# A change to a kernel

A Trainium2 kernel in raw Bass. Each change is traced through the code before it is run; then its result is given, and at the end why.

## The inputs

From the reference program:

~~~python
D_MODEL = 1024
BATCH = 1
SEQ = 2048
DEPTH = 1
GRID_W = 64
CTX_LEN = 256
D_MIX = D_MODEL
D_CONF = D_MIX // 4
D_SC = D_MIX // 4
GLA_HEADS = 4
GLA_DK = D_MIX // 4 // GLA_HEADS
GLA_DV = D_MIX // 2 // GLA_HEADS
GLA_RANK = 16
GLA_TAU = 16.0
GLA_CHUNK = 32
CONF_K = 31
SC_K = 3
N_EXPERTS = 16
EC_FACTOR = 2
D_EXPERT = D_MODEL
EPS = 1e-6
CONF_IN = 2 * D_CONF
GLA_QK = GLA_HEADS * GLA_DK
GLA_V = GLA_HEADS * GLA_DV
SC_IN = 3 * D_SC
OFF_Q = CONF_IN
OFF_K = OFF_Q + GLA_QK
OFF_V = OFF_K + GLA_QK
OFF_AF = OFF_V + GLA_V
OFF_AB = OFF_AF + GLA_RANK
OFF_R = OFF_AB + GLA_RANK
OFF_SC = OFF_R + GLA_V
D_IN = OFF_SC + SC_IN
SPLITS = [OFF_Q, OFF_K, OFF_V, OFF_AF, OFF_AB, OFF_R, OFF_SC]
kernel_name = 'hybrid_conformer_gla_shortconv_ec_moe_dit'
_drawn_inputs = setup_inputs
def setup_inputs(seed: int = 0) -> dict:
    key = jax.random.key(seed)
    ks = jax.random.split(key, 32)
    f32 = jnp.float32
    nrm = lambda k, shape, scale: jax.random.normal(k, shape, f32) * scale
    L = DEPTH
    return {
        'x': nrm(ks[0], (BATCH, SEQ, D_MODEL), 1.0),
        'c': nrm(ks[1], (BATCH, D_MODEL), 1.0),
        'ctx': nrm(ks[2], (BATCH, CTX_LEN, D_MODEL), 1.0),
        'c_ctx': nrm(ks[3], (D_MODEL,), 1.0),
        'ada_w': nrm(ks[4], (L, D_MODEL, 6 * D_MODEL), 0.5 * D_MODEL ** -0.5),
        'ada_b': nrm(ks[5], (L, 6 * D_MODEL), 0.02),
        'norm1_w': 1.0 + nrm(ks[6], (L, D_MODEL), 0.02),
        'norm2_w': 1.0 + nrm(ks[7], (L, D_MODEL), 0.02),
        'w_in': nrm(ks[8], (L, D_MODEL, D_IN), D_MODEL ** -0.5),
        'conf_dw_w': nrm(ks[9], (L, CONF_K, D_CONF), CONF_K ** -0.5),
        'conf_dw_b': nrm(ks[10], (L, D_CONF), 0.02),
        'conf_ln_w': 1.0 + nrm(ks[11], (L, D_CONF), 0.02),
        'conf_ln_b': nrm(ks[12], (L, D_CONF), 0.02),
        'gla_wa_f': nrm(ks[13], (L, GLA_RANK, GLA_QK), GLA_RANK ** -0.5),
        'gla_ba_f': nrm(ks[14], (L, GLA_QK), 0.02),
        'gla_wa_b': nrm(ks[15], (L, GLA_RANK, GLA_QK), GLA_RANK ** -0.5),
        'gla_ba_b': nrm(ks[16], (L, GLA_QK), 0.02),
        'gla_gn_w': 1.0 + nrm(ks[17], (L, GLA_V), 0.02),
        'sc_w': nrm(ks[18], (L, SC_K, D_SC), SC_K ** -0.5),
        'sc_b': nrm(ks[19], (L, D_SC), 0.02),
        'w_out': nrm(ks[20], (L, D_MIX, D_MODEL), D_MIX ** -0.5),
        'router_w': nrm(ks[21], (L, D_MODEL, N_EXPERTS), D_MODEL ** -0.5),
        'exp_w1': nrm(ks[22], (L, N_EXPERTS, D_MODEL, D_EXPERT), D_MODEL ** -0.5),
        'exp_w3': nrm(ks[23], (L, N_EXPERTS, D_MODEL, D_EXPERT), D_MODEL ** -0.5),
        'exp_w2': nrm(ks[24], (L, N_EXPERTS, D_EXPERT, D_MODEL), D_EXPERT ** -0.5),
        'final_norm_w': 1.0 + nrm(ks[25], (D_MODEL,), 0.02),
    }
def setup_inputs(seed=0):
    import zlib
    import numpy as np
    out = dict(_drawn_inputs(seed))
    spreads = {}
    factors = {'ctx': 6.679,
     'c_ctx': 8.0,
     'norm1_w': 6.098,
     'norm2_w': 23.129,
     'conf_dw_b': 64.0,
     'conf_ln_w': 200.0,
     'conf_ln_b': 200.0,
     'gla_wa_f': 3.759,
     'gla_ba_f': 64.0,
     'gla_wa_b': 2.969,
     'gla_ba_b': 64.0,
     'gla_gn_w': 64.0,
     'sc_b': 64.0,
     'final_norm_w': 22.204}
    for name, (base, spread) in spreads.items():
        noise = np.random.default_rng([zlib.crc32(name.encode()), seed]).standard_normal(out[name].shape)
        drawn = base * np.exp(spread * noise) if base else spread * noise
        out[name] = __import__('jax').numpy.asarray(drawn.astype(out[name].dtype))
    for name, factor in factors.items():
        out[name] = (out[name] * factor).astype(out[name].dtype)
    return out
~~~

## The kernel

This version passes the check below. Parts that the changes do not touch are left out, as marked.

~~~python
import math
from contextlib import ExitStack
import concourse.bass as bass
from concourse import mybir
F32 = mybir.dt.float32
F32R = mybir.dt.float32r
BF16 = mybir.dt.bfloat16
F16 = mybir.dt.float16
I32 = mybir.dt.int32
U32 = mybir.dt.uint32
ALU = mybir.AluOpType
ACT = mybir.ActivationFunctionType
AX = mybir.AxisListType
P = 128
D = 1024
KD = D // P
L = 2048
# ... lines 18 to 25 left out
HEADS = 4
# ... lines 27 to 36 left out
NB = 512
# ... lines 38 to 47 left out
    def sb(name, shape, dt=F32):
        return stack.enter_context(nc.sbuf_tensor(name, shape, dt))
# ... lines 50 to 59 left out
def rsqrt(nc, link, y, x, t):
    link(nc.vector.tensor_scalar(y.bitcast(I32), x.bitcast(I32), 1, None, ALU.logical_shift_right))
    link(nc.vector.tensor_scalar(y.bitcast(I32), y.bitcast(I32), -1.0, float(0x5F3759DF), ALU.mult, ALU.add))
    for _ in range(3):
        link(nc.vector.tensor_tensor(t, y, y, ALU.mult))
        link(nc.vector.scalar_tensor_tensor(t, t, -0.5, x, ALU.mult, ALU.mult))
        link(nc.vector.scalar_tensor_tensor(y, t, 1.5, y, ALU.add, ALU.mult))
def phase_project(nc, v, sem, block, low, top, tail):
# ... lines 68 to 144 left out
    with ExitStack() as st:
        sb, _ = alloc(nc, st)
        zbuf, acc = sb("zbuf", [P, L]), sb("acc", [P, L])
        zone = nc.sbuf_base
        kd, qd, vt = sb("kd", [P, NB]), sb("qd", [P, NB]), sb("vt", [P, NB])
# ... lines 150 to 156 stand in the diff
        fac_k, fac_q = sb("fac_k", [P, NB // P, 2]), sb("fac_q", [P, NB // P, 2])
        one = sb("one", [P, 1])
        wraw = sb("wraw", [P, KD, P])
        gap = sb("gap", [P, 8])
# ... lines 161 to 163 left out
        v.state = [nc.alloc_sbuf_tensor_at(f"state{g}", [P, NPAIR, DV], F32, offset=top + g * NPAIR * DV * 4)
# ... lines 165 to 188 left out
        S = {n: sem("b_" + n) for n in (
            "w_loaded", "w_hi_ready", "w_lo_ready", "multiplied", "act_read", "gate_ready", "z_ready", "tap_added",
            "conv_stored", "cleared", "filled", "cut", "mask_ready", "wab_loaded0", "wab_loaded1", "a_loaded",
            "k_loaded", "q_loaded", "v_loaded",
            "logits_ready", "head_exps", "head_products", "v_turned",
            "k_turned", "v_read", "k_read", "updated", "u_read", "forward_ready", "u_stored", "q4p_stored", "scores_ready",
            "early_copied", "late_copied", "masked", "outputs_ready", "o_read", "o_stored", "rows_loaded",
# ... lines 196 to 204 left out
        v.done = {"multiplied": (S["multiplied"], NU), "act_read": (S["act_read"], act_reads(NU - 1)),
                  "z_ready": (S["z_ready"], dve_reads(NU - 1)), "o_stored": (S["o_stored"], 16 * 4 * HEADS),
                  "q4p_stored": (S["q4p_stored"], 16 * 4 * HEADS), "conv_stored": (S["conv_stored"], 32),
                  "rows_stored": (S["rows_stored"], 32), "u_read": (S["u_read"], NJ), "forward_ready": (S["forward_ready"], forward_steps(NJ - 1)),
                  "a_ready": (S["head_products"], through(PRODUCTS, NJ - 1, "a")),
      "k_read": (S["k_read"], NJ), "o_read": (S["o_read"], 4 * HEADS),
                  "logits_ready": (S["logits_ready"], NJ)}
        for r in range(1, 9):
            v.done[f"area{r}"] = (S["multiplied"], LAST + r)
# ... lines 214 to 216 left out
        def wait(eng, s, value):
            if value > 0:
                eng.wait_ge(S[s], value)
# ... lines 220 to 261 left out
        def back_step(dve, g, k):
# ... lines 263 to 265 left out
            nc.vector.scalar_tensor_tensor(v.state[g][B, c, :], v.state[g][B, c + 1, :], v.pair_decay[B, g, c:c + 1],
                                           v.state[g][B, c, :], ALU.mult, ALU.add).then_inc(backward[g], 1)
        @block.sync
        def _(sp):
# ... lines 270 to 275 left out
            def gate_weights(h):
                if h >= 2:
                    sp.wait_ge(S["logits_ready"], 5 * (h - 1))
                for f, (wa, ba) in enumerate(((v.gla_wa_f, v.gla_ba_f), (v.gla_wa_b, v.gla_ba_b))):
                    d = slice(f * DK, (f + 1) * DK)
                    sp.dma_start(wab[f * RANK:(f + 1) * RANK, h % 2, d], wa[0, :, h * DK:(h + 1) * DK]
                                 ).then_inc(S[f"wab_loaded{h % 2}"], 16)
                    sp.dma_start(wab[32:33, h % 2, d], ba[0:1, h * DK:(h + 1) * DK]
                                 ).then_inc(S[f"wab_loaded{h % 2}"], 16)
            def part_loads(j):
# ... lines 286 to 292 stand in the diff
                if p == 0:
                    wait_stored(sp, max(tile_at[OFF_K + P * (h // 2)], tile_at[V_OF[h]]))
                elif p == 1:
                    wait_stored(sp, tile_at[OFF_Q + P * (h // 2)])
                wait(sp, "logits_ready", j)
                sp.dma_start(af[0:32, 0:w], v.uT[OFF_A:OFF_A + 32, o:o + w]).then_inc(S["a_loaded"], 16)
# ... lines 299 to 312 left out
            def part_stores(j):
                h, p = parts[j]
                np_ = span(j)[1] // P
                sp.wait_ge(S["u_read"], j + 1)
                sp.wait_ge(S["forward_ready"], forward_steps(j))
# ... lines 318 to 321 left out
                if lat(j):
                    sp.wait_ge(S["o_read"], lat_before(j) + 1)
# ... lines 324 to 363 left out
            sp.wait_ge(S["cleared"], 1)
# ... lines 365 to 374 left out
            for u in range(NSLOT):
# ... lines 376 to 391 left out
                if u == conv_stop[1]:
# ... lines 393 to 396 left out
                    for g in range(HEADS):
                        sp.dma_start(v.state[g][F, 1:NSTEP + 1, :], v.upd[g, F, 1:NSTEP + 1, :]).then_inc(state_loaded[g], 16)
                        sp.dma_start(v.state[g][B, 1:NPAIR, :], v.upd[g, B, 1:NPAIR, :]).then_inc(state_loaded[g], 16)
                tail.sync_ahead(sp, u - LAST)
        @block.gpsimd
        def _(pool):
# ... lines 403 to 409 left out
            def query_store(j):
                h, p = parts[j]
                if lat(j):
                    wait_products(pool, j, "q4p")
                    pool.dma_start(v.prep[h, :, (p - 1) * NB:p * NB], q4[:, :]).then_inc(S["q4p_stored"], 16)
            pool.memset(v.ident[:, :], 0.0).then_inc(S["constants_set"], 1)
            pool.memset(v.epsc[:, :], EPS).then_inc(S["constants_set"], 1)
            pool.memset(one[:, :], 1.0).then_inc(S["constants_set"], 1)
            pool.memset(swide[:, :, :], 0.0).then_inc(S["constants_set"], 1)
            pool.wait_ge(S["constants_set"], 4)
            pool.affine_select(out=v.ident[:, :], in_=v.ident[:, :], compare_op=ALU.not_equal, fill=1.0,
# ... lines 421 to 428 stand in the diff
            pool.memset(fac_q[:, :, :], 1.0).then_inc(S["filled"], 1)
            pool.memset(m_up[:, :], 1.0).then_inc(S["filled"], 1)
            pool.wait_ge(S["filled"], 5)
# ... lines 432 to 441 left out
        def _(act):
# ... lines 443 to 467 left out
            def logs(j):
# ... lines 469 to 476 left out
                nc.scalar.activation(ke[:, 0:w], ke[:, 0:w], ACT.Ln, bias=1.0).then_inc(S["head_exps"], 1)
# ... lines 478 to 483 left out
            def exps(j):
# ... lines 485 to 504 left out
                nc.scalar.activation(q1[:, :], dm[:, :], ACT.Exp, bias=lnq[:, :], scale=1.0 / TAU).then_inc(S["head_exps"], 1)
                wait_exps(act, j, "q1_decay")
                nc.scalar.activation(dm[:, :], dm[:, :], ACT.Exp, scale=-1.0 / TAU).then_inc(S["head_exps"], 1)
                nc.scalar.activation(bs[:, :], bs[:, :], ACT.Exp, bias=lnq[:, :], scale=1.0 / TAU).then_inc(S["head_exps"], 1)
            def key_rows(j):
# ... lines 510 to 512 left out
                nc.scalar.activation(ktok[:, 0:np_, :], bvk[:, 0:np_ * P], ACT.Copy).then_inc(S["k_read"], 1)
# ... lines 514 to 519 left out
            def update(j):
# ... lines 521 to 523 left out
                nc.scalar.activation(ust[B, 0:np_, :], bu[B, 0:np_ * P], ACT.Copy).then_inc(S["u_read"], 1)
            def outputs(j):
# ... lines 526 to 528 left out
                nc.scalar.activation(ost[:, :], bsf[:, :], ACT.Copy).then_inc(S["o_read"], 1)
# ... lines 530 to 534 left out
            def root(g):
                c = slice(2 * g, 2 * g + 2)
                act.wait_ge(S["squares_ready"], 2 * g + 2)
                nc.scalar.activation(msq[:, c], ssq[:, c], ACT.Ln, bias=v.epsc[:, :], scale=1.0 / D
# ... lines 539 to 551 left out
            def modulate(n):
# ... lines 553 to 556 left out
                nc.scalar.activation(hf[n % 4][:, :], tpb[n % 4][:, 0:2 * P], ACT.Identity,
                                     bias=v.shift1[:, s, k:k + 1], scale=v.scale1[:, s, k:k + 1]
# ... lines 559 to 605 left out
        def _(dve):
# ... lines 607 to 620 left out
            def deferred(d):
# ... lines 622 to 634 left out
                nc.vector.scalar_tensor_tensor(to, xb[d % 5][:, :], col, to, ALU.mult, ALU.add).then_inc(S["piece_added"], 1)
# ... lines 636 to 638 left out
            def rows():
                dve.wait_ge(S["rows_loaded"], 48)
                dve.wait_ge(S["mods_turned"], 1)
                nc.vector.tensor_tensor(m16[:, :], bsf[0:16, 0:P], a16[:, :], ALU.add).then_inc(S["rows_ready"], 1)
                nc.vector.tensor_tensor(m8, bsf[0:8, P:2 * P], a8, ALU.add).then_inc(S["rows_link"], 1)
                dve.wait_ge(S["rows_link"], 1)
                nc.vector.scalar_tensor_tensor(m8, m8, 1.0, n8, ALU.add, ALU.mult).then_inc(S["rows_ready"], 1)
            def masks(j):
# ... lines 647 to 652 left out
                nc.vector.scalar_tensor_tensor(pt[:, :, :], v.ident[:, :].unsqueeze(1).to_broadcast(wide), 1.0, pt[:, :, :],
                                               ALU.add, ALU.mult).then_inc(S["masked"], 1)
            def decays(j):
# ... lines 656 to 663 left out
                nc.vector.tensor_tensor_scan(bs[F, 0:w], begin[F, 0:w], ke[F, 0:w], 0.0, ALU.mult, ALU.add)
                nc.vector.tensor_tensor_scan(bs[B, 0:w][:, ::-1], begin[B, 0:w], ke[B, 0:w][:, ::-1], 0.0,
                                             ALU.mult, ALU.add).then_inc(S["head_products"], 1)
# ... lines 667 to 677 left out
                nc.vector.tensor_tensor(gsum[:, 0:np_], end2[:, :, 0], end2[:, :, 1], ALU.add).then_inc(S["head_products"], 1)
# ... lines 679 to 709 left out
            def forward(j):
# ... lines 711 to 716 left out
                for t in range(nf):
                    wait(dve, "forward_ready", n + t)
                    if c0 + t == 0:
                        nc.vector.tensor_copy(ust[F, 0, :], bu[F, 0:P]).then_inc(S["forward_ready"], 1)
                    else:
                        of = t - 1 if t else (1 if c0 == 2 else 3)
                        nc.vector.scalar_tensor_tensor(ust[F, t, :], ust[F, of, :], v.pair_decay[F, h, c0 + t:c0 + t + 1],
                                                       bu[F, t * P:(t + 1) * P], ALU.mult, ALU.add
                                                       ).then_inc(S["forward_ready"], 1)
            def tap(ch, k):
# ... lines 727 to 730 left out
                if k == 0:
                    dve.wait_ge(S["z_ready"], 4 * (ch + 1))
                    wait(dve, "conv_stored", 16 * ch)
                    nc.vector.tensor_scalar(acc[:, :], zbuf[:, :], wcol, v.vcol[:, R_DWB + ch:R_DWB + ch + 1],
                                            ALU.mult, ALU.add).then_inc(S["tap_added"], 1)
# ... lines 736 to 738 left out
                nc.vector.scalar_tensor_tensor(a3[:, :, lo:hi], z3[:, :, lo + s:hi + s], wcol,
                                               a3[:, :, lo:hi], ALU.mult, ALU.add).then_inc(S["tap_added"], 1)
# ... lines 741 to 754 left out
            link(nc.vector.tensor_scalar(st2, st1, 1.0, None, ALU.add))
# ... lines 756 to 773 left out
            link(nc.vector.tensor_tensor(modt, bvk[:, 0:32].rearrange("p (j s) -> p s j", s=2),
                                         v.vcol[:, R_AB:R_AB + 16].unsqueeze(1).to_broadcast([P, 2, 16]), ALU.add))
            link(nc.vector.tensor_copy(v.shift1[:, :, :], modt[:, :, 0:8]))
            nc.vector.scalar_tensor_tensor(v.scale1[:, :, :], modt[:, :, 8:16], 1.0,
                                           v.vcol[:, R_N1:R_N1 + 8].unsqueeze(1).to_broadcast([P, 2, 8]),
                                           ALU.add, ALU.mult).then_inc(S["mod_ready"], 1)
# ... lines 780 to 785 left out
            done = [0, 0]
            for u in range(NSLOT):
# ... lines 788 to 796 left out
                for ch in range(2):
                    if conv_start[ch] <= u < conv_stop[ch]:
                        upto = -(-CONF_K * (u + 1 - conv_start[ch]) // (conv_stop[ch] - conv_start[ch]))
                        for k in range(done[ch], upto):
                            tap(ch, k)
                        done[ch] = upto
# ... lines 803 to 821 left out
            assert done == [CONF_K, CONF_K]
        @block.tensor
        def _(pe):
# ... lines 825 to 877 left out
            def logits(j):
# ... lines 879 to 884 left out
                nc.tensor.matmul(zb[:, 0:w], wab[:, h % 2, :], af[:, 0:w], start=True, stop=True
# ... lines 886 to 890 left out
            def scores(j):
# ... lines 892 to 894 left out
                wait(pe, "o_read", n)
# ... lines 896 to 909 left out
            def update(j):
                pe.wait_ge(S["k_read"], j + 1)
                pe.wait_ge(S["v_read"], j + 1)
                wait(pe, "u_read", j)
                if j:
                    pe.wait_ge(S["forward_ready"], forward_steps(j - 1))
# ... lines 916 to 937 left out
            for u in range(NSLOT):
# ... lines 939 to 946 left out
                if u - 1 in begins:
# ... lines 948 to 950 left out
                    wait(pe, "k_read", j)
# ... lines 952 to 966 left out
def tail_stage(nc, v, sem, low, high):
    NBK, TILES = L // NB, NB // P
    HALF = D // 2
    NQ = 2 * NT
    def cols(t):
        return slice((t % TILES) * P, (t % TILES + 1) * P)
# ... lines 973 to 979 left out
    if True:
# ... lines 981 to 995 left out
        qp = [take(f"qp{i}", [P, NB]) for i in range(2)]
        sq, rs = [take(f"sq{i}", [P, NB]) for i in range(2)], [take(f"rs{i}", [P, NB]) for i in range(2)]
        ones = take("ones", [P, P])
        sr = [take(f"sr{i}", [P, NB]) for i in range(2)]
# ... lines 1000 to 1007 left out
        def gates_of(i):
            return (sr_first if i < HEADS else sr)[i % 2]
        def short_of(m):
# ... lines 1011 to 1017 stand in the diff
            "mods_loaded", "router_loaded", "x_loaded0", "x_loaded1",
            "cat_hi_ready", "cat_lo_ready", "y_ready", "y_read", "x2_ready", "row_squares", "row_log", "row_root",
# ... lines 1020 to 1025 stand in the diff
        def stages_done(eng, r):
            for s, n in v.stage_done[r]:
                eng.wait_ge(s, n)
        def wait(eng, s, value):
            if value > 0:
                eng.wait_ge(S[s], value)
# ... lines 1032 to 1034 left out
        def block_in(sp, n):
            if n >= 2:
                sp.wait_ge(S["cat_lo_ready"], TILES * (n - 1))
            if n == 1:
                sp.wait_ge(S["gated"], HEADS)
                sp.wait_ge(S["short_ready"], 2)
            wait(sp, "centred", n)
            for ch in range(2):
                sp.dma_start(cat[n % 2][:, ch, :], v.accT[ch * P:(ch + 1) * P, n * NB:(n + 1) * NB]
                             ).then_inc(S["conv_loaded"], 16)
            for h in range(HEADS):
                wait(sp, "added", HEADS * (n - 1) + h + 1)
# ... lines 1047 to 1057 stand in the diff
        def short_in(sp, m):
            n, ch = divmod(m, 2)
            wait(sp, "short_ready", m)
            lo, hi = max(0, n * NB - 1), min(L, (n + 1) * NB + 1)
            to = lo - (n * NB - 1)
            for j in range(3):
                r = OFF_SC + j * DCONF + ch * P
                sp.dma_start(short_of(m)[:, j, to:to + hi - lo], v.uT[r:r + P, LC + lo:LC + hi]
                             ).then_inc(S["short_loaded"], 16)
        def sync_ahead(sp, r):
# ... lines 1068 to 1075 stand in the diff
            if r == 4:
# ... lines 1077 to 1103 stand in the diff
                gate_in(sp, HEADS * n + 2)
                gate_in(sp, HEADS * n + 3)
            sp.wait_ge(S["recycled"], 1)
            sp.wait_ge(S["gated"], HEADS * NBK)
# ... lines 1108 to 1112 left out
        def pool_ahead(pool, r):
            if r == 0:
                done(pool, "logits_ready")
                pool.memset(ones[:, :], 1.0).then_inc(S["ones_set"], 1)
            if r in (4, 6):
                done(pool, f"area{r}")
# ... lines 1119 to 1121 left out
        def pool_body(pool):
# ... lines 1123 to 1131 left out
            done(pool, "multiplied")
# ... lines 1133 to 1151 left out
        def pe_mean(pe, n):
            pe.wait_ge(S["conv_loaded"], 32 * (n + 1))
            wait(pe, "log_ready", 5 * (n - 1) + 1)
            for ch in range(2):
                last = nc.tensor.matmul(bm[:, :], ones[:, :], cat[n % 2][:, ch, :], start=(ch == 0), stop=(ch == 1))
            last.then_inc(S["mean_ready"], 1)
        def pe_spread(pe, n):
            pe.wait_ge(S["centred"], n + 1)
            for ch in range(2):
                pe.wait_ge(S["squares_ready"], 6 * n + ch + 1)
                nc.tensor.matmul(bm[:, :], ones[:, :], sq[ch][:, :], start=(ch == 0), stop=(ch == 1)
                                 ).then_inc(S["squares_summed"], 1)
        def pe_inter(pe, i):
            n, h = divmod(i, HEADS)
# ... lines 1166 to 1182 stand in the diff
                pe_mean(pe, n)
            if k < 4:
                pe_inter(pe, HEADS * n + k)
            if k == 1:
                pe_spread(pe, n)
            if 2 <= k < 6:
# ... lines 1189 to 1198 stand in the diff
                if half == 0:
                    pe.wait_ge(S["cat_lo_ready"], t + 1)
                wait(pe, "y_read", q - 2)
                c = slice(half * HALF, (half + 1) * HALF)
# ... lines 1203 to 1208 left out
            def turn(t, b):
# ... lines 1210 to 1213 left out
                for j in range(4):
                    k = 4 * b + j
                    last = nc.tensor.transpose((bi if apart else bt)[:, j * P:(j + 1) * P],
                                               h2[t % 2][:, k * P:(k + 1) * P], v.ident[:, :])
                last.then_inc(S["turned"], 1)
            def route(t):
                pe.wait_ge(S["turn_read"], 2 * t + 2)
                if t == 0:
                    pe.wait_ge(S["router_loaded"], 16)
                wait(pe, "exp_ready", t)
                for k in range(KD):
                    last = nc.tensor.matmul(bl[:, 0:NE], h2t[:, k, :], rw[:, k, :], start=(k == 0), stop=(k == KD - 1))
# ... lines 1226 to 1233 stand in the diff
                    multiply(q)
                if q % 2 and 0 <= (q - 5) // 2 < NT:
                    route((q - 5) // 2)
# ... lines 1237 to 1240 left out
                for n, k in mixing(q):
                    pe_mix(pe, n, k)
# ... lines 1243 to 1257 left out
        def w_high(act, k):
            act.wait_ge(S[f"w_loaded{k // 4}"], 16)
            nc.scalar.activation(wo_hi[k // 4][:, k % 4, :], raw[k // 4][:, k % 4, :], ACT.Copy).then_inc(S["w_hi_ready"], 1)
        def act_square(act, n, s):
            wait(act, "squares_summed", 6 * n + s - 1)
            if s < 2:
                act.wait_ge(S["centred"], n + 1)
            else:
                act.wait_ge(S["added"], HEADS * n + s - 1)
            nc.scalar.activation(sq[s % 2][:, :], cat[n % 2][:, s, :], ACT.Square).then_inc(S["squares_ready"], 1)
        def act_root(act, n, r):
# ... lines 1269 to 1275 stand in the diff
        def act_silu(act, n):
            act.wait_ge(S["scaled"], 5 * n + 1)
            for ch in range(2):
                z = cat[n % 2][:, ch, :]
                nc.scalar.activation(z, z, ACT.Silu, bias=v.vcol[:, R_LNB + ch:R_LNB + ch + 1],
                                     scale=v.vcol[:, R_LNW + ch:R_LNW + ch + 1]).then_inc(S["silu_ready"], 1)
            nc.scalar.preload_act_table_set("natural_log_exp_and_others")
        def act_mix(act, n, k):
            if k == 1:
                act_square(act, n, 0)
                act_square(act, n, 1)
            if 2 <= k < 6:
                act_square(act, n, k)
            if 2 <= k < 7:
                act_root(act, n, k - 2)
            if k == 6:
                act_silu(act, n)
# ... lines 1293 to 1303 stand in the diff
                if t % TILES == 0:
                    n = t // TILES
                    act.wait_ge(S["gated"], HEADS * (n + 1))
                    act.wait_ge(S["silu_ready"], 2 * (n + 1))
                    act.wait_ge(S["short_ready"], 2 * (n + 1))
                nc.scalar.activation(ct_hi[t % 2][:, :, :], cat[t // TILES % 2][:, :, cols(t)], ACT.Copy
                                     ).then_inc(S["cat_hi_ready"], 1)
            def row_root(t):
# ... lines 1312 to 1316 left out
                nc.scalar.activation(lns[:, c], ssq[:, c], ACT.Ln, bias=v.epsc[:, :], scale=1.0 / D
# ... lines 1318 to 1320 left out
            def turned(t, b):
# ... lines 1322 to 1324 left out
                nc.scalar.activation(h2t[:, 4 * b:4 * b + 4, :], (bi if apart else bt)[:, :].rearrange(
                    "p (k c) -> p k c", c=P), ACT.Copy).then_inc(S["turn_read"], 1)
            def expo(t):
# ... lines 1328 to 1339 stand in the diff
                if q % 2 == 0 and 0 <= (q - 4) // 2 < NT:
                    turned((q - 4) // 2, 0)
                if q % 2 and 0 <= (q - 5) // 2 < NT:
# ... lines 1343 to 1345 left out
                for n, k in mixing(q):
                    act_mix(act, n, k)
# ... lines 1348 to 1353 left out
        def w_low(dve, k):
            dve.wait_ge(S["w_hi_ready"], k + 1)
            nc.vector.tensor_tensor(wo_lo[k // 4][:, k % 4, :], raw[k // 4][:, k % 4, :], wo_hi[k // 4][:, k % 4, :],
                                    ALU.subtract).then_inc(S["w_lo_ready"], 1)
        def dve_centre(dve, n):
            dve.wait_ge(S["mean_ready"], n + 1)
            z = cat[n % 2][:, 0:2, :]
            nc.vector.scalar_tensor_tensor(z, bm[:, :].unsqueeze(1).to_broadcast([P, 2, NB]), -1.0 / DCONF, z,
                                           ALU.mult, ALU.add).then_inc(S["centred"], 1)
        def dve_add(dve, i):
            n, h = divmod(i, HEADS)
# ... lines 1365 to 1371 stand in the diff
            nc.vector.tensor_tensor(z, z, rs[5 * n % 2][:, :].unsqueeze(1).to_broadcast([P, 2, NB]), ALU.mult
                                    ).then_inc(S["scaled"], 1)
        def dve_gate(dve, i):
            n, h = divmod(i, HEADS)
            r = 5 * n + 1 + h
            o = cat[n % 2][:, 2 + h, :]
            dve.wait_ge(S["root_ready"], r + 1)
            nc.vector.scalar_tensor_tensor(o, o, v.vcol[:, R_GN + h:R_GN + h + 1], rs[r % 2][:, :], ALU.mult, ALU.mult
                                           ).then_inc(S["scaled"], 1)
            dve.wait_ge(S["scaled"], r + 1)
            dve.wait_ge(S[f"gate_loaded{i % 2}"], 16 * (i // 2 + 1))
            nc.vector.tensor_tensor(o, o, gates_of(i)[:, :], ALU.mult).then_inc(S["gated"], 1)
# ... lines 1384 to 1388 left out
        def dve_short(dve, m):
            n, ch = divmod(m, 2)
            lo, hi = (1 if n == 0 else 0), (NB + 1 if n == NBK - 1 else NB + 2)
            z, y = short_of(m)[:, 2, :], cat[n % 2][:, 6 + ch, :]
            def w(t):
                return v.vcol[:, R_SCW + 2 * t + ch:R_SCW + 2 * t + ch + 1]
            dve.wait_ge(S["short_loaded"], 48 * (m + 1))
            if n >= 2:
                dve.wait_ge(S["cat_lo_ready"], TILES * (n - 1))
            dve_short_link(dve, nc.vector.tensor_tensor(z[:, lo:hi], z[:, lo:hi], short_of(m)[:, 1, lo:hi], ALU.mult))
            dve_short_link(dve, nc.vector.tensor_scalar(y, z[:, 1:NB + 1], w(1), v.vcol[:, R_SCB + ch:R_SCB + ch + 1],
                                               ALU.mult, ALU.add))
            dve_short_link(dve, nc.vector.scalar_tensor_tensor(y[:, lo:], z[:, lo:NB], w(0), y[:, lo:], ALU.mult, ALU.add))
            dve_short_link(dve, nc.vector.scalar_tensor_tensor(y[:, :hi - 2], z[:, 2:hi], w(2), y[:, :hi - 2],
                                                      ALU.mult, ALU.add))
            nc.vector.tensor_tensor(y, y, short_of(m)[:, 0, 1:NB + 1], ALU.mult).then_inc(S["short_ready"], 1)
        def dve_mix(dve, n, k):
            i = HEADS * n
            if k == 1:
                dve_centre(dve, n)
            if 1 <= k < 5:
                dve_add(dve, i + k - 1)
            if k == 2:
                dve_short(dve, 2 * n)
            if k == 3:
                dve_scale_conv(dve, n)
            if 4 <= k < 7:
                dve_gate(dve, i + k - 4)
            if k == 5:
                dve_short(dve, 2 * n + 1)
# ... lines 1419 to 1429 stand in the diff
                nc.vector.tensor_tensor(ct_lo[t % 2][:, :, :], cat[t // TILES % 2][:, :, cols(t)], ct_hi[t % 2][:, :, :],
                                        ALU.subtract).then_inc(S["cat_lo_ready"], 1)
            def result(q):
# ... lines 1433 to 1445 left out
                nc.vector.tensor_tensor(xt[t % 2][:, c], xt[t % 2][:, c], y, ALU.add).then_inc(S["x2_ready"], 1)
            def normal(t):
# ... lines 1448 to 1451 left out
                nc.vector.tensor_tensor(h2[t % 2][:, :], h2[t % 2][:, :], mb[:, 1, :], ALU.add).then_inc(S["h2_ready"], 1)
            def soft_max(t):
                dve.wait_ge(S["logits_ready"], t + 1)
                nc.vector.tensor_reduce(nmax[:, t:t + 1], bl[:, 0:NE], AX.X, ALU.max, negate=True
                                        ).then_inc(S["max_ready"], 1)
            def normalise(t):
                dve.wait_ge(S["exp_ready"], t + 1)
                nc.vector.reciprocal(erec[:, t:t + 1], esum[:, t:t + 1]).then_inc(S["soft_link"], 1)
# ... lines 1460 to 1470 stand in the diff
                if q % 2 == 0 and 0 <= (q - 6) // 2 < NT:
                    soft_max((q - 6) // 2)
                if q % 2 and 0 <= (q - 7) // 2 < NT:
                    normalise((q - 7) // 2)
                for n, k in mixing(q):
                    dve_mix(dve, n, k)
# ... lines 1477 to 1494 left out
def route_stage(nc, v, sem, low, high):
# ... lines 1496 to 1509 left out
    if True:
# ... lines 1511 to 1517 left out
        onesb, before, far = (take(n, [P, P], BF16, 2) for n in ("onesb", "before", "far"))
# ... lines 1519 to 1538 left out
        S = {n: sem("r_" + n) for n in (
            "apart_ready", "row_ready", "quarter_ready", "steps_made", "mask8_ready", "scan_set", "steps_set", "lanes_ready",
            "before_ready", "far_ready", "same_ready",
            "aff_turned", "aff_stored", "silu_ready", "bias_loaded", "parts_counted", "counts_summed", "thr_spread", "thr_turned",
            "masks_ready", "scans_ready", "above_ranked", "ties_ranked", "above_read", "hot_low_ready", "low_weighted",
            "tokens_placed", "hot_high_ready", "blocks_ready", "found_ready", "list_ready", "gate_ready",
# ... lines 1545 to 1616 left out
        def emit(block):
# ... lines 1618 to 1670 left out
            def _(act):
                act.wait_ge(S["lanes_ready"], 1)
                act.wait_ge(S["row_ready"], 2)
                nc.scalar.activation(pick[:, :, :], lanes[:, :, :], ACT.Abs, bias=row16[:, 0:1]
                                     ).then_inc(S["pick_far"], 1)
                act.wait_ge(S["pick_far"], 1)
                nc.scalar.activation(pick[:, :, :], pick[:, :, :], ACT.Relu, bias=1.0, scale=-1.0
# ... lines 1678 to 1687 left out
            def _(dve):
# ... lines 1689 to 1697 left out
                for i in range(ROUNDS):
                    tried = cand[:, :] if i else steps_of[:, 0, :]
                    dve.wait_ge(S["steps_made"], i + 2)
                    for j in range(3):
                        nc.vector.tensor_scalar(over[:, j, :], afft[:, :], tried[:, j + 1:j + 2].bitcast(F32), None,
                                                ALU.is_ge, ALU.add, accum_out=part_count[:, j:j + 1]
# ... lines 1704 to 1710 left out
                    if i < EXACT:
                        link(nc.vector.tensor_scalar(cand[:, :], base[:, :], inc[:, 0:1], None, ALU.add))
                    else:
                        link(nc.vector.tensor_scalar(step[:, :], inc[:, 0:1], 0.0, None, ALU.add))
# ... lines 1715 to 1724 left out
                for i, (src, cum) in enumerate(((above, cum_above), (eq, cum_eq))):
                    dve.wait_ge(S["masks_ready"], i + 1)
                    nc.vector.tensor_tensor_scan(flat(cum[:, :, :]), flat(begin[:, :, :]), flat(src[:, :, :]), 0.0,
                                                 ALU.mult, ALU.add).then_inc(S["scans_ready"], 1)
# ... lines 1729 to 1732 left out
                link(nc.vector.tensor_scalar(high16[:, :, :], token_major, HALF_WAY - (SUB - 1) / 2, None, ALU.add))
                link(nc.vector.scalar_tensor_tensor(low16[:, :, :], token_major, HALF_WAY, high16[:, :, :],
                                                    ALU.add, ALU.subtract))
# ... lines 1736 to 1756 left out
                def gate_rows(i):
                    c = slice(i * 512, (i + 1) * 512)
                    return nc.vector.tensor_tensor(v.gate2[:, c], bgate[i][:, :], bias2[:, c], ALU.add)
                gate_rows(0)
                dve.wait_ge(S["list_ready"], 1)
                for s, bank in enumerate((btok, bcnt)):
                    nc.vector.tensor_scalar(v.gidx[s][:, :], bank[:, 0:1], 0.0, None, ALU.add
# ... lines 1764 to 1783 left out
def phase_experts(nc, v, sem, block, start):
    NI, NR = 24, 4
    FD = KD
    with ExitStack() as st:
        _, ps = alloc(nc, st)
        at = [start]
        def sb(name, shape, dt=F32):
            tile = nc.alloc_sbuf_tensor_at(name, shape, dt, offset=at[0])
            at[0] += -(-math.prod(shape[1:]) * 4 // 32) * 32
            return tile
# ... lines 1794 to 1812 left out
        bt = [ps(f"ebt{i}", [P, 512]) for i in range(2)]
        by = [ps(f"eby{i}", [P, 512]) for i in range(4)]
        S = {n: sem("e_" + n) for n in (
            "w_hi_ready", "w_lo_ready", "item_multiplied", "silu_ready", "hidden_ready", "hidden_hi_ready",
            "hidden_lo_ready", "turned", "x_hi_ready", "x_lo_ready", "y_ready", "gathered0", "gathered1",
            "scattered0", "scattered1", "scatter_over", "gates_loaded0", "gates_loaded1", "scatter_index_ready",
            "pause_set", "carried", "weight_loaded", "squares_ready", "row_ready", "rows_stored", "sum_ready",
            "row_log_ready", "row_root_ready", "last_summed", "picked_ready", "picked_stored", "dve_link")}
# ... lines 1821 to 1824 left out
        def wait(eng, s, value):
            if not isinstance(value, int) or value > 0:
                eng.wait_ge(s, value)
# ... lines 1828 to 1848 left out
        if True:
# ... lines 1850 to 1867 left out
            def _(pool):
                def carry(n):
                    wait(pool, S["carried"], n)
                    pool.tensor_tensor(pause[:, 1:2], pause[:, 0:1], pause[:, 0:1], ALU.add).then_inc(S["carried"], 1)
# ... lines 1872 to 1897 left out
                def scatter(s):
                    pool.indirect_dma_start(out=v.x2d, out_offset=bass.IndirectOffsetOnAxis(ap=sidx[s][:, :], axis=0),
                                            in_=yo[s][:, :], in_offset=None, compute_op=ALU.add
# ... lines 1901 to 1922 left out
            def _(pe):
                def turn(e, j):
# ... lines 1925 to 1928 left out
                    for k in range(4):
                        last = nc.tensor.transpose(bt[j % 2][:, k * P:(k + 1) * P],
# ... lines 1931 to 1977 left out
            def _(act):
# ... lines 1979 to 1990 left out
                def tok_hi(e, j):
                    s, k0 = j // 2, 4 * (j % 2)
                    act.wait_ge(S["turned"], e * 4 + (j + 1))
                    nc.scalar.activation(xt_hi[:, k0:k0 + 4, s * P:(s + 1) * P],
                                         bt[j % 2][:, :].rearrange("p (k c) -> p k c", c=P), ACT.Copy
# ... lines 1996 to 2003 left out
                def root(first, end):
                    c = slice(first, end)
                    act.wait_ge(S["squares_ready"], end)
                    nc.scalar.activation(msq[:, c], ssq[:, c], ACT.Ln, bias=v.epsc[:, :], scale=1.0 / D
# ... lines 2008 to 2059 left out
            def _(dve):
# ... lines 2061 to 2073 left out
                def tok_lo(e, j):
                    s, k0 = j // 2, 4 * (j % 2)
                    dve.wait_ge(S["x_hi_ready"], e * 4 + (j + 1))
                    nc.vector.tensor_tensor(xt_lo[:, k0:k0 + 4, s * P:(s + 1) * P],
                                            bt[j % 2][:, :].rearrange("p (k c) -> p k c", c=P),
                                            xt_hi[:, k0:k0 + 4, s * P:(s + 1) * P], ALU.subtract).then_inc(S["x_lo_ready"], 1)
                def index(dst, e, s, signal):
                    nc.vector.tensor_scalar(dst[s][:, :], v.tok[:, :, s][:, bass.ds(e, 1)], 0.0, None, ALU.add
                                            ).then_inc(signal, 1)
                def roots(first, end):
                    c = slice(first, end)
                    dve.wait_ge(S["squares_ready"], end)
                    link(nc.vector.tensor_scalar(msq[:, c], ssq[:, c], 1.0 / D, EPS, ALU.mult, ALU.add))
# ... lines 2087 to 2095 left out
                def picked(s):
# ... lines 2097 to 2106 left out
                    nc.vector.tensor_tensor(yo[s][:, :], yo[s][:, :], xs[s][:, :], ALU.add).then_inc(S["sum_ready"], 1)
# ... lines 2108 to 2175 left out
def trunk_kernel(nc, v):
    in_use = []
    v.prep, v.intra, v.upd, v.modrows = (nc.dram_tensor(n, shape, F32, kind="Internal").ap() for n, shape in (
        ("prep", (HEADS, P, L)), ("intra", (HEADS, P, L)), ("upd", (HEADS, P, L // P + 2, DV)), ("modrows", (3 * D,))))
# ... lines 2180 to 2183 left out
    with ExitStack() as keep:
        sb, ps = alloc(nc, keep)
        v.ident = sb("ident", [P, P])
        v.epsc = sb("epsc", [P, 1])
# ... lines 2188 to 2248 left out
~~~

## The check

Each version is built for the chip and then run in the instruction-level simulator with its race detector on. The run must end, and the outputs must be finite and agree with the reference within bounds. A version can fail by a data race, a semaphore race, a deadlock, NaN or inf, wrong values, a read of memory that it has not written, or a refusal by the build. The simulator fills memory that was never written with NaN and refuses most reads of bytes that still belong to an earlier tile. The race detector takes semaphore waits and drains, with what follows from them, as order. Queue order serves between TensorE's matmuls and transposes, except in the row-tile case below; on another engine it does not order a compute instruction's write after an earlier compute instruction's read, whatever the distance. It also counts as data races, when nothing orders them, two engines on one PSUM bank and 32-partition quadrant, reads included; two matmuls from different row tiles of one tiling mode into one bank and quadrant; and two Pool instructions in which different Q7 cores both read or both write the same 16 partitions, the cores being counted from each operand's start partition. A wait on an engine's compute instruction covers its earlier compute instructions. Most reads of SBUF or PSUM bytes last written under another tensor's name are refused, padding included.

## Change 1, to the kernel above

~~~diff
--- before.py
+++ after.py
@@ -150,7 +150,7 @@
         ke, bs, dm, q1, kc, q4, kp = (sb(n, [P, NB]) for n in ("ke", "bs", "dm", "q1", "kc", "q4", "kp"))
         ktok, vtok, ust = (sb(n, [P, 4, P]) for n in ("ktok", "vtok", "ust"))
         pt, ost = sb("pt", [P, 4, P]), sb("ost", [P, NB])
-        wab, af = sb("wab", [33, 2, P]), sb("af", [33, NB])
+        wab, af = sb("wab", [P, 2, P]), sb("af", [P, NB])
         begin, m_up = sb("begin", [P, NB], BF16), sb("m_up", [P, P])
         lnq = sb("lnq", [P, 1])
         mg, gsum = sb("mg", [P, 2, NB // CH]), sb("gsum", [P, NB // P])
@@ -286,7 +286,7 @@
                 h, p = parts[j]
                 o, w = span(j)
                 if j == 0:
-                    sp.wait_ge(S["cleared"], 2)
+                    sp.wait_ge(S["cleared"], 3)
                     sp.wait_ge(S["pieces_summed"], 3)
                 if j == 1:
                     sp.wait_ge(S["rows_stored"], 32)
@@ -421,8 +421,10 @@
                                base=0, pattern=[[-1, P]], channel_multiplier=1).then_inc(S["constants_set"], 1)
             pool.memset(wab[:, :, :], 0.0).then_inc(S["cleared"], 1)
             pool.wait_ge(S["cleared"], 1)
+            pool.memset(af[:, :], 0.0).then_inc(S["cleared"], 1)
+            pool.wait_ge(S["cleared"], 2)
             pool.memset(af[32:33, :], 1.0).then_inc(S["cleared"], 1)
-            pool.wait_ge(S["cleared"], 2)
+            pool.wait_ge(S["cleared"], 3)
             pool.memset(begin[:, :], 1.0).then_inc(S["filled"], 1)
             pool.memset(lnq[:, :], -0.5 * math.log(DK)).then_inc(S["filled"], 1)
             pool.memset(fac_k[:, :, :], 1.0).then_inc(S["filled"], 1)
@@ -1011,7 +1013,7 @@
             return scu_first if m < 2 else scu
         by, (bt, bl, bm, bi, bn) = v.bank[0:3], v.bank[3:8]
         S = {n: sem("d_" + n) for n in (
-            "ones_set", "conv_loaded", "query_loaded0", "query_loaded1", "gate_loaded0", "gate_loaded1", "short_loaded",
+            "ones_set", "conv_loaded", "query_loaded0", "query_loaded1", "query_ahead0", "query_ahead1", "gate_loaded0", "gate_loaded1", "short_loaded",
             "w_loaded0", "w_loaded1", "w_hi_ready", "w_lo_ready",
             "mean_ready", "centred", "squares_ready", "squares_summed", "log_ready", "root_ready", "scaled",
             "inter_ready", "added", "gated", "silu_ready", "short_product", "short_link", "short_ready",
@@ -1020,6 +1022,14 @@
             "h2_link", "h2_ready", "x2_stored0", "x2_stored1", "h2_stored0", "h2_stored1", "turned", "turn_read",
             "logits_ready", "max_ready", "exp_ready", "soft_link", "aff_ready", "left", "recycled")}
         o_loaded = [sem(f"d_o{h}") for h in range(HEADS)]
+        def inter_bank(i):
+            return bt if i < HEADS and i % 2 else bi
+        def norm_bank(i):
+            return bl if i < HEADS and i % 2 else bn
+        def query_of(i):
+            return sr[i % 2] if i in (2, 3) else qp[i % 2]
+        def query_sem(i):
+            return S[f"query_ahead{i % 2}"] if i in (2, 3) else S[f"query_loaded{i % 2}"]
         def done(eng, *names):
             for n in names:
                 eng.wait_ge(*v.done[n])
@@ -1047,11 +1057,13 @@
                 sp.dma_start(cat[n % 2][:, 2 + h, :], v.intra[h, :, n * NB:(n + 1) * NB]).then_inc(o_loaded[h], 16)
         def query_in(sp, i):
             n, h = divmod(i, HEADS)
-            wait(sp, "inter_ready", i - 1)
-            sp.dma_start(qp[i % 2][:, :], v.prep[h, :, n * NB:(n + 1) * NB]).then_inc(S[f"query_loaded{i % 2}"], 16)
+            wait(sp, "inter_ready", i - 1 if i >= 6 else (i - 3 if i >= 4 else 0))
+            sp.dma_start(query_of(i)[:, :], v.prep[h, :, n * NB:(n + 1) * NB]).then_inc(query_sem(i), 16)
         def gate_in(sp, i):
             n, h = divmod(i, HEADS)
             wait(sp, "gated", i - 1)
+            if i in (HEADS, HEADS + 1):
+                sp.wait_ge(S["inter_ready"], HEADS)
             r = OFF_R + h * DV
             sp.dma_start(gates_of(i)[:, :], v.uT[r:r + DV, LC + n * NB:LC + (n + 1) * NB]
                          ).then_inc(S[f"gate_loaded{i % 2}"], 16)
@@ -1068,8 +1080,8 @@
             if r == 2:
                 done(sp, "area2")
                 block_in(sp, 0)
-                query_in(sp, 0)
-                query_in(sp, 1)
+                for i in range(HEADS):
+                    query_in(sp, i)
                 stages_done(sp, 2)
                 gate_in(sp, 0)
                 gate_in(sp, 1)
@@ -1077,27 +1089,29 @@
                 stages_done(sp, 4)
                 short_in(sp, 0)
             if r == 5:
-                query_in(sp, 2)
                 short_in(sp, 1)
-            if r == 6:
-                query_in(sp, 3)
-            if r == 8:
+            if r == 7:
                 gate_in(sp, 2)
                 gate_in(sp, 3)
         def sync_body(sp):
             done(sp, "multiplied", "rows_stored")
+            block_in(sp, 1)
             sp.dma_start(mb[:, :, :], v.modrows.rearrange("(j n) -> j n", n=D).partition_broadcast(P)
                          ).then_inc(S["mods_loaded"], 16)
+            query_in(sp, HEADS)
+            query_in(sp, HEADS + 1)
             stages_done(sp, 8)
             sp.sem_inc(S["left"], 1)
             sp.dma_start(rw[:, :, :], v.router_w[0].rearrange("(k p) e -> p k e", p=P)).then_inc(S["router_loaded"], 16)
             for n in range(1, NBK):
-                query_in(sp, HEADS * n)
-                query_in(sp, HEADS * n + 1)
+                if n > 1:
+                    query_in(sp, HEADS * n)
+                    query_in(sp, HEADS * n + 1)
                 short_in(sp, 2 * n)
                 gate_in(sp, HEADS * n)
                 gate_in(sp, HEADS * n + 1)
-                block_in(sp, n)
+                if n > 1:
+                    block_in(sp, n)
                 query_in(sp, HEADS * n + 2)
                 short_in(sp, 2 * n + 1)
                 query_in(sp, HEADS * n + 3)
@@ -1166,17 +1180,17 @@
             if n == 0:
                 pe.wait_ge(*v.state_loaded[h])
                 pe.wait_ge(*v.backward[h])
-            pe.wait_ge(S[f"query_loaded{i % 2}"], 16 * (i // 2 + 1))
-            wait(pe, "added", i)
+            pe.wait_ge(query_sem(i), 16 if i < HEADS else 16 * (i // 2))
+            wait(pe, "added", i if n else i - 1)
             for j in range(TILES):
-                last = nc.tensor.matmul(bi[:, j * P:(j + 1) * P], v.state[h][:, TILES * n + j + 1, :],
-                                        qp[i % 2][:, j * P:(j + 1) * P], start=True, stop=True)
+                last = nc.tensor.matmul(inter_bank(i)[:, j * P:(j + 1) * P], v.state[h][:, TILES * n + j + 1, :],
+                                        query_of(i)[:, j * P:(j + 1) * P], start=True, stop=True)
             last.then_inc(S["inter_ready"], 1)
         def pe_norm(pe, i):
             n, h = divmod(i, HEADS)
             pe.wait_ge(S["squares_ready"], 6 * n + 3 + h)
-            wait(pe, "log_ready", 5 * n + 1 + h if h else 5 * n)
-            nc.tensor.matmul(bn[:, :], ones[:, :], sq[h % 2][:, :], start=True, stop=True
+            wait(pe, "log_ready", (5 * n + 1 + h if h else 5 * n) if n else (h if h >= 2 else 0))
+            nc.tensor.matmul(norm_bank(i)[:, :], ones[:, :], sq[h % 2][:, :], start=True, stop=True
                              ).then_inc(S["squares_summed"], 1)
         def pe_mix(pe, n, k):
             if k == 0:
@@ -1189,10 +1203,18 @@
                 pe_norm(pe, HEADS * n + k - 2)
         def tensor_ahead(pe, r):
             if r == 3:
-                done(pe, "u_read", "forward_ready", "k_read", "o_read")
+                done(pe, "u_read", "forward_ready", "k_read", "o_read", "a_ready")
                 pe.wait_ge(S["ones_set"], 1)
-            if 3 <= r < 9:
-                pe_mix(pe, 0, r - 3)
+                pe_mean(pe, 0)
+                pe_inter(pe, 0)
+                pe_inter(pe, 1)
+            if r == 4:
+                pe_spread(pe, 0)
+                pe_inter(pe, 2)
+                pe_inter(pe, 3)
+            if r in (5, 6):
+                pe_norm(pe, 2 * (r - 5))
+                pe_norm(pe, 2 * (r - 5) + 1)
         def tensor_body(pe):
             def multiply(q):
                 t, half = divmod(q, 2)
@@ -1226,8 +1248,6 @@
                 last.then_inc(S["logits_ready"], 1)
             done(pe, "act_read", "z_ready", "a_ready")
             pe.sem_inc(S["left"], 1)
-            for k in range(6, 8):
-                pe_mix(pe, 0, k)
             n_gate = 0
             for q in range(NQ + 6):
                 if q < NQ:
@@ -1269,7 +1289,7 @@
             i = 5 * n + r
             act.wait_ge(S["squares_summed"], 6 * n + r + 2)
             wait(act, "scaled", i - 1)
-            nc.scalar.activation(rs[i % 2][:, :], (bn if r else bm)[:, :], ACT.Ln, bias=v.epsc[:, :],
+            nc.scalar.activation(rs[i % 2][:, :], (norm_bank(HEADS * n + r - 1) if r else bm)[:, :], ACT.Ln, bias=v.epsc[:, :],
                                  scale=1.0 / (DV if r else DCONF)).then_inc(S["log_ready"], 1)
             act.wait_ge(S["log_ready"], i + 1)
             nc.scalar.activation(rs[i % 2][:, :], rs[i % 2][:, :], ACT.Exp, scale=-0.5).then_inc(S["root_ready"], 1)
@@ -1293,11 +1313,27 @@
         def scalar_ahead(act, r):
             if r == 3:
                 nc.scalar.preload_act_table_set("natural_log_exp_and_others")
-            if 3 <= r < 9:
-                act_mix(act, 0, r - 3)
-            if 6 <= r < 9:
-                w_high(act, 2 * (r - 6))
-                w_high(act, 2 * (r - 6) + 1)
+            if r == 4:
+                act_square(act, 0, 0)
+                act_square(act, 0, 1)
+                w_high(act, 0)
+                w_high(act, 1)
+            if r == 5:
+                act_square(act, 0, 2)
+                act_square(act, 0, 3)
+                act_root(act, 0, 0)
+                w_high(act, 2)
+                act_silu(act, 0)
+            if r == 6:
+                act_square(act, 0, 4)
+                act_square(act, 0, 5)
+                act_root(act, 0, 1)
+                act_root(act, 0, 2)
+                w_high(act, 3)
+            if r == 7:
+                act_root(act, 0, 3)
+                act_root(act, 0, 4)
+                w_high(act, 4)
         def scalar_body(act):
             def cat_hi(t):
                 wait(act, "y_ready", 2 * (t - 1))
@@ -1328,12 +1364,11 @@
                 act.wait_ge(S["max_ready"], t + 1)
                 nc.scalar.activation(v.aff[:, t, :], bl[:, 0:NE], ACT.Exp, bias=nmax[:, t:t + 1],
                                      accum_out=esum[:, t:t + 1]).then_inc(S["exp_ready"], 1)
-            for k in range(6, 8):
-                act_mix(act, 0, k)
-                w_high(act, k)
             done(act, "multiplied")
             act.sem_inc(S["left"], 1)
             cat_hi(0)
+            for k in range(5, 8):
+                w_high(act, k)
             for q in range(NQ + 7):
                 if q % 2 == 0 and 0 <= (q - 2) // 2 < NT:
                     row_root((q - 2) // 2)
@@ -1365,7 +1400,7 @@
             dve.wait_ge(S["inter_ready"], i + 1)
             dve.wait_ge(o_loaded[h], 16 * (n + 1))
             o = cat[n % 2][:, 2 + h, :]
-            nc.vector.tensor_tensor(o, o, bi[:, :], ALU.add).then_inc(S["added"], 1)
+            nc.vector.tensor_tensor(o, o, inter_bank(i)[:, :], ALU.add).then_inc(S["added"], 1)
         def dve_scale_conv(dve, n):
             dve.wait_ge(S["root_ready"], 5 * n + 1)
             z = cat[n % 2][:, 0:2, :]
@@ -1419,11 +1454,27 @@
             if k == 6:
                 dve_gate(dve, i + 3)
         def vector_ahead(dve, r):
-            if 3 <= r < 9:
-                dve_mix(dve, 0, r - 3)
-            if 6 <= r < 9:
-                w_low(dve, 2 * (r - 6))
-                w_low(dve, 2 * (r - 6) + 1)
+            if r == 4:
+                dve_centre(dve, 0)
+                dve_add(dve, 0)
+                dve_add(dve, 1)
+            if r == 5:
+                w_low(dve, 0)
+                w_low(dve, 1)
+                dve_add(dve, 2)
+                dve_add(dve, 3)
+                dve_scale_conv(dve, 0)
+                dve_short(dve, 0)
+                w_low(dve, 2)
+            if r == 6:
+                dve_gate(dve, 0)
+                dve_gate(dve, 1)
+                dve_short(dve, 1)
+                w_low(dve, 3)
+            if r == 7:
+                dve_gate(dve, 2)
+                dve_gate(dve, 3)
+                w_low(dve, 4)
         def vector_body(dve):
             def cat_lo(t):
                 dve.wait_ge(S["cat_hi_ready"], t + 1)
@@ -1460,11 +1511,10 @@
                 dve.wait_ge(S["soft_link"], t + 1)
                 nc.vector.tensor_scalar(v.aff[:, t, :], v.aff[:, t, :], erec[:, t:t + 1], None, ALU.mult
                                         ).then_inc(S["aff_ready"], 1)
-            for k in range(6, 8):
-                dve_mix(dve, 0, k)
-                w_low(dve, k)
             dve.sem_inc(S["left"], 1)
             cat_lo(0)
+            for k in range(5, 8):
+                w_low(dve, k)
             for q in range(NQ + 8):
                 if 0 <= q - 1 < NQ:
                     result(q - 1)
~~~

### Trace

1. The hunks in order.
   - `wab` goes from [33,2,P] to [P,2,P] and `af` from [33,NB] to [P,NB].
   - `part_loads(0)` waits `cleared` ≥ 3 instead of 2.
   - Pool adds `memset(af, 0.0)` before the row-32 memset, with waits at 2 and 3.
   - Semaphores `query_ahead0/1` are new, with helpers `inter_bank` (bt/bi), `norm_bank` (bl/bn), `query_of` (sr/qp) and `query_sem`.
   - `query_in` and `gate_in` get new waits.
   - `sync_ahead` and `sync_body` are reordered; `block_in(1)` moves to the front of the body.
   - `pe_inter` and `pe_norm` get new banks and waits, and the ahead functions are rescheduled on PE, ACT and DVE.
   - The `k in range(6, 8)` prologues go; `w_high`/`w_low` 5 to 7 follow `cat_hi(0)`/`cat_lo(0)`.

2. `wab` and `af`. A [33,x] tile already reserves its bytes on all 128 partitions, so no space is added. The logits matmul reads `wab[:, h % 2, :]` and `af[:, 0:w]`, now K=128. Both are zeroed on all rows, row 32 of `af` is 1.0, and rows 33 to 127 are 0 × 0. The values do not change.

3. `cleared` counts. The memsets give wab 1, af 2, af row 32 3. The other visible consumer is `sp.wait_ge(S["cleared"], 1)` at line 364, which stands before what are probably the `gate_weights` loads into `wab`; 1 still means wab is cleared. The `af[0:32]` load waits for 3. `filled` keeps its count of 5.

4. Does the larger `af`/`wab` write reach bytes another tensor owns? The allocator reserves all partitions, so it reaches no other `sb` tensor; tensors placed by `alloc_sbuf_tensor_at` are not covered by this.

5. Bank map. `by = v.bank[0:3]` and `bt, bl, bm, bi, bn` are banks 3 to 7. For block 0, i=1 and 3 now use bt (bank 3) and bl (bank 4). Were these free at r=3? The projection phase owns banks in that period: `bsf`, `bvk`, `bu`, `zb` and the multiply banks. PE at r=3 waits u_read, forward_ready, k_read, o_read and the added `a_ready`, which is `head_products` through the last "a" product. The added wait suggests that one of the new banks holds `zb` or the sum read for "a". `logits_ready` orders PE work, and ACT reads `zb` ahead of a product. The bank map is in left-out lines. The multiply banks could be 0 to 2, matching `by`, whose first use follows "act_read" and "z_ready" in the body. `a_ready` was formerly waited only in the body, before the later bt/bl use, which fits bt or bl being zb, so the added wait closes it.

6. PE trip for block 0. At r=3: mean(0) on bm; inter 0 on bi, inter 1 on bt. `wait(added, i-1)` is none for i=0 and 0 for i=1. At r=4: spread on bm waits centred 1; inter 2 on bi waits added 1 (add 0 read bi); inter 3 on bt waits added 2 (add 1 read bt). At i=4, n=1, `added` ≥ 4 covers bi. The first `turn` into bt comes after DVE's add 3, and its chain through h2 orders it.

7. norm 0 is on bn with no `log_ready` wait; norm 1 on bl with no `log_ready` wait; norm 2 on bn needs log_ready ≥ 2. Log events are root 0 (bm) → 1, root 1 (bn, norm 0) → 2, root 2 (bl, norm 1) → 3. But does `log_ready` count one per root? Exp increments `root_ready`, so yes. norm 2 needs 2, closed; norm 3 with h=3 needs 3, closed. Norm 4 (n=1, h=0) waits 5, so every block 0 log is over. `bl` next receives route(0), which waits on turned h2 far later; ACT's read of norm 3 in bl is log 5, ahead of cat_hi(0) on ACT through `gated`.

8. sq buffers. norm h reads sq[h%2]. `act_square(s)` waits squares_summed ≥ s−1. s=2 overwrites sq[0], waits 1 (spread ch 0). s=3 waits 2; s=4 waits 3 (norm 0); s=5 waits 4 (norm 1). PE norms 0 and 1 come at r=5, ACT squares 4 and 5 at r=6; closed.

9. rs buffers and root waits. root r writes rs[i%2], wait `scaled` i−1. root 2 waits scaled 1 (dve_scale_conv, r=5). root 3 waits scaled 2 and root 4 waits 3, from gates 0 and 1 at r=6. Root 2 at r=6 needs squares_summed 4, given by norm 1 at r=5. All inside the cross-engine order.

10. Deadlock scan over the slots. ACT r=4 squares 0 and 1 need centred (DVE r=4), which needs mean (PE r=3). PE r=4 spread needs squares 1 and 2. DVE r=4 adds 0 and 1 need inter 1 and 2. PE inter 2 needs added 1. ACT r=5 squares 2 and 3 need added 1 and 2. DVE r=5 adds 2 and 3 need inter 3 and 4, then scale_conv needs root 1 (ACT r=5), which needs spread. Before it, w_low(0), (1) need w_hi 2 from ACT r=4. ACT silu needs scaled 1 from DVE r=5, which follows root 0 on ACT. ACT w_high(2) precedes silu and DVE w_low(2) follows; fine. PE r=5 norms 0 and 1 need squares 3 and 4; `squares_ready` 6n+3+h holds. PE r=6 norm 2 needs squares 5 and log 2, and ACT r=6 does square 4 then 5, root 1, root 2. square 5 needs squares_summed 4, met. norm 3 needs squares 6, log 3: ACT gets there without PE. DVE r=6 gates 0 and 1 need root 2, 3, then gate_loaded 16 each. Gates 2, 3 at r=7 need gate loads at sync r=7: `wait gated` 1 and 2, given by r=6.

11. Weights. w_high(k) waits `w_loaded{k // 4}`. k=4 at r=7 waits w_loaded1; that load was earlier due for k=4,5 at r=8. Pool issues loads at r in (4, 6) into lines left out, after `area4`/`area6`. If area6 is the second half, it precedes r=7. Could `raw[1]` alone be recycled from raw[0]? It is indexed k//4, separate. w_high 5 to 7 follow cat_hi(0); the PE multiply needs w_lo 8 in left-out lines; DVE's cat_lo(0) needs only cat_hi 1. No cycle.

12. Does `wo_hi`/`wo_lo`[1] space become free at r=7 on ACT and DVE? Writing index 4 was at r=8 before. The areas belong to projection slots. w_high(4) carries only `w_loaded1`, whose load waits on area6. Formerly w_high(0) was at r=6 and now it is at r=4, right after the pool's area4 load. ACT writes wo_hi[0]; the area holding it is not shown. The same doubt applies to rs and sq: rs at r=5 was root 0 at r=3+2=5, unchanged; sq at r=4 unchanged. cat at r=2 is unchanged.

13. Query buffers. `query_of(2)=sr[0]`, `query_of(3)=sr[1]`, loaded at sync r=2 after area2. Formerly sr was first loaded in the body, while block 0 gates used `sr_first`. That split suggests sr lay in an area not free early. Old qp loads at r=2 were adjacent in the take order: qp, sq, rs, ones, sr. But `sq` is first written by ACT at r=4, `rs` at r=5 and `ones` by Pool at r=0 after only logits_ready. `ones` lies just before `sr`, and is ready at r=0, so this area is likely in the freed `wab`/GLA zone. sr follows `ones` directly, so early freedom is plausible. What does sp hold at r=2? It waits area2 before block_in(0).
   The bytes under sr may be GLA tiles. The prep loads need q4p_stored; old query_in(0,1) had the same need.

14. Semaphores. query_ahead0/1 each get one load of 16. query_loaded0 gets i=0, then 4, 6, ...: at i=4 the total is 32 = 16·(4//2); i=6 gives 48. At i=5, 32; i=0 waits 16. Right. qp[0] at i=4 is overwritten after inter_ready ≥ 1, i=5 ≥ 2, i=6 ≥ 5, i=7 ≥ 6. Correct. sr[0] is overwritten by gate_in(4), which waits inter_ready 4, covering inter 2 and 3.

15. `block_in(1)` at body start. It waits gated 4, short_ready 2, centred 1, and added 1 to 4: all from r ≤ 7, so no cycle with `stages_done(8)` or `left`. cat[1] bytes: formerly written after "left" and stages_done(8), plus query and short loads. Now only `multiplied` and `rows_stored` precede. Whose bytes are cat[1]? If cat[1] overlaps the projection's staging buffers, in-flight stage stores of round 8 would still be read. `mb` was loaded before stages_done(8) too, and the move behind `multiplied` looks placed for that. The accT rows: conv stores are waited by `conv_stored` earlier. The allocation is not printed.

16. Semaphore total: two more names against the 256 on the core, of which some are reserved, and sem release is unseen.

17. Weighing. All printed counters close. The residual risks are region ownership: cat[1] before stages_done(8), sr at r=2, w_high(0) at r=4, bank 3 at r=3 and bank 4 at r=5. The riskiest new access is inter 1 into bt at r=3, closed by the added `"a_ready"` in `done(pe, "u_read", "forward_ready", "k_read", "o_read", "a_ready")`. The forecast is a pass; a data race would be the alternative.

Verdict before the run: it passes the check (chance of passing: 69 in 100).

### Result

The version passed the check. It also gave the right result on a Trainium2 chip.

## Why change 1 passed

A near version failed with a semaphore race:

~~~text
SemaphoreRace: PE (I-7886) waits for semaphore $102 d_query_loaded0 >= 16, which can be met by SP (I-659) (incremented it to 16) and also by SP (I-661) (incremented it to 32): on hardware the wait may pass after either.
~~~

From that version to this one:

~~~diff
--- before.py
+++ after.py
@@ -1014,5 +1014,5 @@
         by, (bt, bl, bm, bi, bn) = v.bank[0:3], v.bank[3:8]
         S = {n: sem("d_" + n) for n in (
-            "ones_set", "conv_loaded", "query_loaded0", "query_loaded1", "gate_loaded0", "gate_loaded1", "short_loaded",
+            "ones_set", "conv_loaded", "query_loaded0", "query_loaded1", "query_ahead0", "query_ahead1", "gate_loaded0", "gate_loaded1", "short_loaded",
             "w_loaded0", "w_loaded1", "w_hi_ready", "w_lo_ready",
             "mean_ready", "centred", "squares_ready", "squares_summed", "log_ready", "root_ready", "scaled",
@@ -1029,4 +1029,6 @@
         def query_of(i):
             return sr[i % 2] if i in (2, 3) else qp[i % 2]
+        def query_sem(i):
+            return S[f"query_ahead{i % 2}"] if i in (2, 3) else S[f"query_loaded{i % 2}"]
         def done(eng, *names):
             for n in names:
@@ -1057,5 +1059,5 @@
             n, h = divmod(i, HEADS)
             wait(sp, "inter_ready", i - 1 if i >= 6 else (i - 3 if i >= 4 else 0))
-            sp.dma_start(query_of(i)[:, :], v.prep[h, :, n * NB:(n + 1) * NB]).then_inc(S[f"query_loaded{i % 2}"], 16)
+            sp.dma_start(query_of(i)[:, :], v.prep[h, :, n * NB:(n + 1) * NB]).then_inc(query_sem(i), 16)
         def gate_in(sp, i):
             n, h = divmod(i, HEADS)
@@ -1179,5 +1181,5 @@
                 pe.wait_ge(*v.state_loaded[h])
                 pe.wait_ge(*v.backward[h])
-            pe.wait_ge(S[f"query_loaded{i % 2}"], 16 * (i // 2 + 1))
+            pe.wait_ge(query_sem(i), 16 if i < HEADS else 16 * (i // 2))
             wait(pe, "added", i if n else i - 1)
             for j in range(TILES):
~~~

The easiest place to break was the query loads. `sync_ahead` at `r == 2` now issues `query_in` for all four heads. For these four, `wait(sp, "inter_ready", i - 1 if i >= 6 else (i - 3 if i >= 4 else 0))` waits for nothing, so loads 0 and 2 can be in flight together.

In the near version both incremented `query_loaded0`, while the matmul of i=0 waited for 16. The message shows that clash: SP I-659 reaches 16, I-661 reaches 32, and PE I-7886 could pass after either. These are likely loads 0 and 2 and the wait of `pe_inter(0)`.

The message shows the rule: a wait must not be satisfiable by an increment that it did not count and that is ordered neither after the wait nor after the increments that it counted. The Trainium skill's DMA page gives the chip side: two DMAs in flight on one semaphore can fill each other's count.

`query_sem` closes it. Loads 2 and 3 go to `query_ahead0` and `query_ahead1`, one load each. `query_loaded0` then gets load 0 (16), load 4 (32) and load 6 (48). Load 4 waits `inter_ready` ≥ 1, so matmul 0 has passed its wait; load 6 waits ≥ 5, so matmul 4 has passed its own. The odd side uses ≥ 2 and ≥ 6. The new wait value, `16 if i < HEADS else 16 * (i // 2)`, matches these totals.

The trace in hindsight. The forecast was right. Step 14 decided it: its totals 16, 32, 48 and thresholds 1, 2, 5, 6 recount correctly. It used the thresholds for buffer overwrites and never asked whether a later load could meet an earlier wait, the real danger; for loads 4 and later the same lines close both, for loads 2 and 3 `query_sem` closes the real danger.

Step 15 is false in "Now only `multiplied` and `rows_stored` precede": `block_in(1)` also waits `gated` 4, `short_ready` 2 and `centred` 1, then `added` 1 to 4.

Steps 3, 5, 11, 12, 13, 15 and 16 rested partly on left-out lines or guesses. The pass shows no fault in the early uses of `sr`, `cat[1]`, the weight areas and banks 3 and 4, without naming the guarding lines. Step 17 named a different riskiest access.

To carry over. When loads are hoisted so that two run ahead of their consumers, check that no wait counts only one of two in flight on one semaphore, and that each later load on it that could meet an earlier wait is issued only after that wait has passed or after the loads which that wait counted have completed.
